# A change to a kernel

A Trainium2 kernel in raw Bass. Each change is traced through the code before it is run; then its result is given, and at the end why.

## The inputs

From the reference program:

~~~python
D_MODEL = 1024
BATCH = 1
SEQ = 1024
DEPTH = 1
DEC_BATCH = 8
DEC_SEQ = 4
PAST_LEN = 4096
PAGE_SIZE = 128
D_CONV = D_MODEL // 2
CONV_WIDTH = 3
N_HEADS = 8
HEAD_DIM = 64
D_ATTN = N_HEADS * HEAD_DIM
Q_BLOCK = 128
FORGET_BIAS_INIT = 3.0
N_MEM = 256
N_XHEADS = 4
XHEAD_DIM = 128
D_XATTN = N_XHEADS * XHEAD_DIM
N_GROUPS = 4
EXPERTS_PER_GROUP = 8
N_EXPERTS = N_GROUPS * EXPERTS_PER_GROUP
TOP_K = 2
D_EXPERT = D_MODEL // 2
ROW_BLOCK = 128
D_IN = 3 * D_CONV + 3 * D_ATTN + N_HEADS + 2 * D_MODEL
RMS_EPS = 1e-6
kernel_name = 'hybrid_conv_fox_hmoe_step'
~~~

The reference program's inputs, by name, type and shape:

~~~text
x_prompt: float32 [1, 1024, 1024]
x_sample: float32 [8, 4, 1024]
cache_k: float32 [1, 320, 128, 8, 64]
cache_v: float32 [1, 320, 128, 8, 64]
cache_logf: float32 [1, 320, 128, 8]
cache_mem_k: float32 [1, 8, 256, 4, 128]
cache_mem_v: float32 [1, 8, 256, 4, 128]
state_conv: float32 [1, 8, 2, 512]
page_table: int32 [8, 32]
mem_prompt: float32 [1, 256, 1024]
norm_mix: float32 [1, 1024]
w_in: float32 [1, 1024, 5128]
b_forget: float32 [1, 8]
conv_w: float32 [1, 3, 512]
conv_b: float32 [1, 512]
w_up_conv: float32 [1, 512, 1024]
w_up_attn: float32 [1, 512, 1024]
w_mix_out: float32 [1, 1024, 1024]
norm_xattn: float32 [1, 1024]
norm_mem: float32 [1, 1024]
w_xq: float32 [1, 1024, 512]
w_xk: float32 [1, 1024, 512]
w_xv: float32 [1, 1024, 512]
w_xo: float32 [1, 512, 1024]
norm_ffn: float32 [1, 1024]
w_router_group: float32 [1, 1024, 4]
w_router_expert: float32 [1, 4, 1024, 8]
w_expert_gate: float32 [1, 32, 1024, 512]
w_expert_up: float32 [1, 32, 1024, 512]
w_expert_down: float32 [1, 32, 512, 1024]
norm_final: float32 [1024]
~~~

## The kernel

This version passes the check below. Parts that the changes do not touch are left out, as marked.

~~~python
from contextlib import ExitStack
import numpy as np
import concourse.bass as bass
from concourse import mybir
F32 = mybir.dt.float32
F32R = mybir.dt.float32r
BF16 = mybir.dt.bfloat16
I32 = mybir.dt.int32
U32 = mybir.dt.uint32
ALU = mybir.AluOpType
ACT = mybir.ActivationFunctionType
AX = mybir.AxisListType.X
# ... lines 13 to 18 left out
NS = DB * DS
NT = SEQ + NS
# ... lines 21 to 23 left out
KC = DC // P
H, HD = 8, 64
DA = H * HD
QH = DS * H
# ... lines 28 to 42 left out
COLS = 3
NC_ = NT // COLS
# ... lines 45 to 48 left out
O_GA = O_FZ + H
# ... lines 50 to 81 left out
        self.full, self.by = full, {"act": by_act, "dve": by_dve}
        self.order, self.index, self.count = [], {}, {"act": 0, "dve": 0}
        self.where, self.before, self.latest, self.turn = [], [], {}, {}
# ... lines 85 to 93 left out
    def bank(self, *tag):
        return self.where[self.index[tag]]
# ... lines 96 to 100 left out
    def made(self, eng, *tag):
        eng.wait_ge(self.full, self.index[tag] + 1)
# ... lines 103 to 105 left out
def build_program(nc, t):
    ctx = ExitStack()
    with ctx:
# ... lines 109 to 130 left out
        convp = new("convp", [P, 4 * KC + 1])
# ... lines 132 to 142 left out
        qs = new("qs", [P, KC, NS])
# ... lines 144 to 169 left out
        wfz = at("wfz", [P, KD, H], w + 8 * 4096)
# ... lines 171 to 173 left out
        lfo = at("lfo", [P, TILES, H], a_o + 16384)
        lf = at("lf", [H, 4, NT], a_u)
        ps = [ctx.enter_context(nc.psum_tensor(f"ps{n}", [P, 1024], F32)) for n in range(4)]
        def bank(n):
            return ps[n // 2][:, (n % 2) * 512:(n % 2) * 512 + 512]
# ... lines 179 to 184 left out
        past = at("past", [P, 2, PAGE * H], w + 3 * 4096)
        after = at("after", [P, 2, H, PAGE], w + 5 * 4096)
        ptot = at("ptot", [P, 2, H], w + 7 * 4096)
# ... lines 188 to 190 left out
        SU = PAGES // 4
        LAG = SU + 2
        NBLK = DA // 32
        kt = [at(f"kt{s}", [P, 4, NBLK, 32], a_ring + 16384 + s * 8192) for s in range(2)]
        kraw = [at(f"kraw{s}", [P, 4, DA], a_o + s * 8192) for s in range(2)]
        VS, MORE_VS = 2, DB * SU - SU - 2
        vpage = [at("vpage0", [P, 4, DA], a_mem), at("vpage1", [P, 4, DA], w + 5 * 4096)] + kraw
        rev = [at(f"rev{p}", [P, SU * PAGE], w + p * 4096) for p in range(2)]
        qgrp = at("qgrp", [P, KC, 2, 2, NS], w + 2 * 4096)
        qblk = [at(f"qblk{p}", [P, 2 * KC, 48], place) for p, place in enumerate((w + 2 * 4096 + 2048, a_gain + 2048))]
# ... lines 201 to 319 left out
        rev_d = nc.dram_tensor("rev_d", (4, H, DB * PAGES * 32), F32, kind="Internal").ap()
        neg_d = nc.dram_tensor("neg_d", (H, NT), F32, kind="Internal").ap()
# ... lines 322 to 327 left out
        tail_got, abs_ready, ln_ready, lf_ready, neg_ready = (
            sem(n) for n in ("tail_got", "abs_ready", "ln_ready", "lf_ready", "neg_ready"))
        stage_stored = [sem(f"stage_stored{p}") for p in range(2)]
        neg_stored, stored = sem("neg_stored"), sem("stored")
        past_in, tables_in, after_ready, rev_stored = (sem(n) for n in ("past_in", "tables_in", "after_ready", "rev_stored"))
# ... lines 333 to 336 left out
        xn_stored, qk_ready, tail_stored = (sem(n) for n in ("xn_stored", "qk_ready", "tail_stored"))
        xn_in = [sem(f"xn_in{n}") for n in range(COLS)]
        k_in = [sem(f"k_in{s}") for s in range(2)]
# ... lines 340 to 345 left out
        kt_ready, st_ready = sem("kt_ready"), sem("st_ready")
# ... lines 347 to 376 left out
        R = Results(sem("result_full"), sem("read_by_act"), sem("read_by_dve"))
        FN = [(f, n) for f in range(KC) for n in range(COLS)]
# ... lines 379 to 384 left out
        for f in range(KC):
            R.add("act", "q", f, COLS - 1)
# ... lines 387 to 390 left out
        for f in range(KC):
            R.add("act", "k", f, COLS - 1)
        R.add("dve", "fz")
        REST = [(f, n) for f in range(KC) for n in range(COLS - 1)]
# ... lines 395 to 402 left out
        UNITS = [(hp, i) for hp in range(H // 2) for i in (0, 7, 1, 6, 2, 5, 3, 4)]
        NU, NSU = len(UNITS), DB * SU
# ... lines 405 to 415 left out
        for n in range(NSU + LAG):
            if n < NSU:
                R.add("act", "sq", n, banks=(5,))
            if 0 < n <= NSU:
# ... lines 420 to 433 left out
            if n == 5:
                R.add("dve", "snew", banks=TURNS)
                R.add("dve", "lf", banks=(0, 1, 4))
# ... lines 437 to 656 left out
        LOADS = {"c0": (conv_columns(0), ("sq", NSU - 1)), "c1": (conv_columns(1), ("po", NU - 1)),
# ... lines 658 to 664 left out
            return 2 if name in ("c0", "c1", "g0", "g1", "g2", "g3") else 1
        def ring_load(sp, name):
            n = RING[name]
            src, after = LOADS[name]
            if after is not None:
                R.made(sp, *after)
            dst = ring[n] if src.shape[1] == KD else ring_xo
            for x in range(ring_parts(name)):
                if ring_parts(name) == 2:
                    sp.dma_start(dst[:, :, x * 256:(x + 1) * 256], src[:, :, x]).then_inc(ring_in[n], 16)
                else:
                    sp.dma_start(dst, src).then_inc(ring_in[n], 16)
        def ring_slot(pe, name):
            n, loaded = RING[name], 0
            for other in RING:
                loaded += ring_parts(other) if RING[other] == n else 0
                if other == name:
                    break
            pe.wait_ge(ring_in[n], 16 * loaded)
            return ring[n]
        def samples(row):
            return row[:, HALO + SEQ:UW].rearrange("p (b s) -> p b s", b=DB)
        def apart(eng):
            eng.sem_inc(passed, 1)
        def unit_pages(eng, n):
            return [eng.value_load(pages[0:1, ds(n * 4 + p, 1)], min_val=0, max_val=N_POOL - 1) for p in range(4)]
        def value_place(n):
            return n % VS if n < MORE_VS else (n - MORE_VS + VS) % 4
        def values_in(n):
            return sum(value_place(m) == value_place(n) for m in range(n))
        def load_keys(eng, n, p, page):
            eng.dma_start(kraw[n % 2][:, p, :], t["cache_k"][ds(page, 1)].rearrange("a s d -> (a s) d")
                          ).then_inc(k_in[n % 2], 16)
        def joined(i):
            return ps[FIN_PE.index(i)][:, :] if i in FIN_PE else resid[:, i, :]
        def memory_rows(h, odd):
            return bank(R.bank("soT", odd)).rearrange("p (h g x) -> p h g x", h=XH, g=DB // 2)[
                :, h, :, odd * 16 + h * DS:odd * 16 + (h + 1) * DS]
        def memory_columns(h, odd):
            return o2T[:, h, SEQ:NT].rearrange("p (g two s) -> p g two s", two=2, s=DS)[:, :, odd, :]
        block = ctx.enter_context(nc.Block())
        @block.sync
        def _(sp):
            def load_x(i):
                sp.dma_start(resid[0:rows_of(i), i, :], t["x"][i * P:i * P + rows_of(i), :]).then_inc(x_in[i], 16)
            load_x(PT), load_x(7)
            sp.dma_start(gain, t["norm_mix"].to_broadcast([P, D])).then_inc(gain_in, 16)
            load_x(6), load_x(5)
            sp.dma_start(consts, t["consts"]).then_inc(consts_in, 16)
            def early_load(slot, c0):
                sp.dma_start(early[slot], w3(t["w_in"], c0 + slot * 256, 256)).then_inc(early_in[slot], 16)
            load_x(4), load_x(3)
            early_load(0, O_Q)
            load_x(2), load_x(1), load_x(0)
            sp.dma_start(pages, t["pages"]).then_inc(tables_in, 16)
            with nc.allow_non_contiguous_dma("page numbers, one per partition"):
                sp.dma_start(pgi, t["pages"].rearrange("a (g p) -> p (a g)", g=2)).then_inc(tables_in, 16)
            sp.dma_start(convp, t["convp"]).then_inc(tables_in, 16)
            early_load(1, O_Q)
            sp.dma_start(early_k, w3(t["w_in"], O_K)).then_inc(early_k_in, 16)
            with nc.allow_non_contiguous_dma("8 columns of w_in"):
                sp.dma_start(wfz, w3(t["w_in"], O_FZ, H)).then_inc(early_k_in, 16)
            sp.wait_ge(tables_in, 48)
            R.read(sp, "nmix", 0, 0), R.read(sp, "nmix", 0, 1)
            def load_unit(n):
                for p, page in enumerate(unit_pages(sp, n)):
                    load_keys(sp, n, p, page)
            def load_rev(b):
                if b >= 2:
                    R.read(sp, "sp", (b - 2) * SU + SU - 1)
                sp.dma_start(rev[b % 2], rev_d.rearrange("g h x -> (g h) x")[:, b * SU * PAGE:(b + 1) * SU * PAGE]
                             .unsqueeze(1).to_broadcast([4 * H, DS, SU * PAGE])).then_inc(rev_in[b % 2], 16)
            def slot_after(k):
                return PROMPT0 + 2 * k * PROMPT_SLOTS // (2 * NU) + 4
            def load_negk(hp):
                for p in range(2):
                    if hp >= 2:
                        k = (hp - 1) * PT - 1
                        R.read(sp, "ps", k, len(chunks(k)) - 1, p)
                    sp.dma_start(negk[hp % 2][p], neg_d[2 * hp + p:2 * hp + p + 1, 0:SEQ].to_broadcast([P, SEQ])
# ... lines 745 to 755 stand in the diff
                    R.made(sp, "q", 1, 1)
                    early_load(0, O_V)
                if n == 8:
                    sp.wait_ge(neg_stored, 16)
                    sp.dma_start(nd, neg_d[:, SEQ:NT].unsqueeze(1).to_broadcast([H, DS, NS])).then_inc(nd_in, 16)
                if n == 9:
                    R.made(sp, "q", 3, 1)
                    early_load(1, O_V)
                if n == 15:
                    R.made(sp, "v", 0, PT - 1)
                    early_load(0, O_K)
                if n == 24:
                    R.made(sp, "v", 1, PT - 1)
                    early_load(1, O_K)
                if n == 27:
                    R.made(sp, "k", 1, 1)
                    load_negk(0)
                if n == 35:
                    R.made(sp, "k", 3, 1)
                    sp.wait_ge(xn_stored, 16)
                    load_negk(1)
                if n == slot_after(PT):
                    load_negk(2)
                if n == slot_after(2 * PT):
                    load_negk(3)
            ring_load(sp, "c0")
            R.made(sp, "po", NU - 1)
            for n in range(COLS):
                sp.dma_start(xnT[:, :, cols_of(n)], xn_d[:, :, cols_of(n)]).then_inc(xn_in[n], 16)
            sp.wait_ge(stage_stored[0], 16 * 5), sp.wait_ge(stage_stored[1], 16 * 4)
            ring_load(sp, "c1")
            sp.dma_start(halo, t["state_conv"]).then_inc(mem_in, 16)
            sp.wait_ge(st_ready, DB)
            sp.dma_start(mem, t["mem_prompt"].rearrange("(i p) d -> p i d", p=P)).then_inc(mem_in, 16)
            R.made(sp, "so", DB - 1)
            sp.wait_ge(v_stored, 32)
            R.read(sp, "pick")
            sp.wait_ge(gain_used, 1)
            sp.dma_start(gain, t["norm_mem"].to_broadcast([P, D])).then_inc(gain_in, 16)
            for name in ("cb", "xk"):
                ring_load(sp, name)
            def load_up_columns(f):
                for x, which in enumerate(("w_up_conv", "w_up_attn")):
                    sp.dma_start(upw[f % 2][:, x], w3(t[which], f * P, P)).then_inc(upw_in[f % 2], 16)
            R.made(sp, "nmem", 1, 1)
            sp.wait_ge(gain_used, 2)
            load_up_columns(0)
            for name in ("xv", "g0", "g1"):
                ring_load(sp, name)
            load_up_columns(1)
            sp.wait_ge(stage_stored[0], 16 * 6), sp.wait_ge(stage_stored[1], 16 * 5)
            for f in range(KD - 1):
                R.made(sp, "yc", f, 1, 1)
                if f in (1, 3, 5):
                    ring_load(sp, ("g2", "g3", "mo0")[f // 2])
                if f + 2 < KD:
                    load_up_columns(f + 2)
            sp.dma_start(gain, t["norm_xattn"].to_broadcast([P, D])).then_inc(gain_in, 16)
            R.made(sp, "p4", KD - 1, 1)
            def load_inputs(i):
                for p in range(2):
                    x0 = (i + p * PAIRS) * P
                    sp.dma_start(xr[p], t["x"][x0:x0 + P, :]).then_inc(xr_in[p], 16)
            load_inputs(0)
            ring_load(sp, "mo1")
            R.made(sp, "yc", KD - 1, 1, 1)
            sp.dma_start(resid[0:NS, PT, :], t["x"][SEQ:NT, :]).then_inc(x_in[PT], 16)
            ring_load(sp, "xo")
            for i in range(1, PAIRS):
                sp.wait_ge(rows_done, 1 + 2 * i)
                load_inputs(i)
            ring_load(sp, "xq")
            sp.dma_start(wr, t["w_router"].rearrange("(k p) n -> p k n", p=P)).then_inc(wr_in, 16)
            R.made(sp, "xq", KC - 1, COLS - 1)
            for b in range(CKS):
                sp.dma_start(ck[b], t["cache_mem_k"][b].rearrange("(i p) d -> p i d", p=P)).then_inc(ck_in[b], 16)
            sp.dma_start(cv, t["cache_mem_v"].rearrange("b (i p) d -> p b i d", p=P)).then_inc(cv_in, 16)
            sp.wait_ge(gain_used, 3)
            sp.dma_start(gain, t["norm_ffn"].to_broadcast([P, D])).then_inc(gain_in, 16)
            for b in range(CKS, DB):
# ... lines 836 to 889 left out
        def _(pe):
# ... lines 891 to 934 left out
            for f in range(KC):
                pe.wait_ge(early_in[f // 2], 16)
                early_product("q", f, COLS - 1, early_columns(f))
                if f == 2:
                    pe.wait_ge(after_ready, TOTALS_READY)
                    for g in range(2):
                        R.pe_free(pe, "later", g)
                        nc.tensor.matmul(bank(R.bank("later", g))[:, 0:H], consts[:, C_PAGES:C_PAGES + P], ptot[:, g, :],
# ... lines 943 to 946 left out
            for f in range(KC):
                early_product("k", f, COLS - 1, early_k[:, :, f * P:(f + 1) * P])
            R.read(pe, "nmix", 0, 0), R.read(pe, "nmix", 0, 1)
            R.pe_free(pe, "fz")
            for k in range(KD):
                for g in range(4):
                    last = nc.tensor.matmul(bank(R.bank("fz"))[g * 32:g * 32 + H, 0:NT // 4], wfz[:, k, :],
# ... lines 954 to 992 left out
            def new_scores():
                pe.wait_ge(qk_ready, 2)
# ... lines 995 to 1001 left out
            def sample_scores(n):
                b = n // SU
                pe.wait_ge(kt_ready, n + 1)
                R.pe_free(pe, "sq", n)
                for x in range(4):
                    first = x // 2 * 16
                    for j in range(KC):
                        last = nc.tensor.matmul(bank(5)[j * 32:(j + 1) * 32, 0:PAGE], qblk[b % 2][:, 2 * j + x % 2, first:first + 32],
                                                kt[n % 2][:, :, 4 * j + x, :], start=x == 0, stop=x == 3)
                last.then_inc(R.full, 1)
            def sort_scores(n):
                R.read(pe, "sq", n)
# ... lines 1014 to 1038 left out
            for n in range(NSU + LAG):
                if n < NSU:
                    sample_scores(n)
                if 0 < n <= NSU:
# ... lines 1043 to 1055 left out
                if n == 5:
                    new_scores()
                    pe.wait_ge(lf_ready, 1)
                    turn(("lf",), lambda b: [(b[0:rows_of(i), i * H:(i + 1) * H], lf[:, 2, i * P:i * P + rows_of(i)])
# ... lines 1060 to 1175 left out
            R.read(pe, "xq", KC - 1, COLS - 1)
# ... lines 1177 to 1455 left out
        def _(act):
# ... lines 1457 to 1484 left out
            for f in range(KC):
                copy_columns("q", f, COLS - 1)
# ... lines 1487 to 1489 left out
            nc.scalar.activation(qs, qT[:, :, SEQ:NT], ACT.Copy).then_inc(qk_ready, 1)
            for f in range(KC):
                copy_columns("k", f, COLS - 1)
            act.drain()
            nc.scalar.activation(ks, kT[:, :, SEQ:NT], ACT.Copy).then_inc(qk_ready, 1)
# ... lines 1495 to 1516 left out
            def copy_scores(n):
                if n >= 2:
                    R.made(act, "sp", n - 2)
                copy(("sq", n), sraw[n % 2], lambda b: b[:, 0:PAGE])
            act.wait_ge(abs_ready, 1)
            nc.scalar.activation(lf[:, 1, :], lf[:, 1, :], ACT.Exp, scale=-1.0)
            act.drain()
            nc.scalar.activation(lf[:, 1, :], lf[:, 1, :], ACT.Ln, bias=1.0).then_inc(ln_ready, 1)
            for n in range(NSU + LAG):
                if n < NSU:
# ... lines 1527 to 1539 left out
                if SU <= n < NSU + SU and n % SU == 0:
# ... lines 1541 to 1709 left out
            expert_odd_y(LAST - 1)
            R.read(act, "db", LAST - 1)
            act.wait_ge(hid_b_ready, LAST)
            act.wait_ge(ya_out[LAST % 2], 16 * (LAST // 2))
            last = act.value_load(nblk[0:1, 1:2], min_val=1, max_val=MAXX + 1)
            with act.Fori(1, n) as j:
                act.wait_ge(more_pe, j * 7 - 5)
                sigmoid_a().then_inc(more_act, 1)
                act.wait_ge(more_pe, j * 7 - 4)
                copy_odd_u().then_inc(more_act, 1)
                act.wait_ge(more_pe, j * 7 - 3)
                copy_hidden_a().then_inc(more_act, 1)
                act.wait_ge(more_dve, j * 4 - 2)
                sigmoid_b().then_inc(more_act, 1)
                act.wait_ge(more_free, j)
                act.wait_ge(more_pe, j * 7 - 2)
                copy_y(y_a[LAST % 2]).then_inc(more_act, 1)
                act.wait_ge(more_pe, j * 7 - 1)
                copy_hidden_b().then_inc(more_act, 1)
                act.wait_ge(more_pe, j * 7)
                copy_odd_y().then_inc(more_act, 1)
                act.wait_ge(more_pe, j * 7 + 1)
                copy_rows(xgT[LAST % 2]).then_inc(more_act, 1)
            nc.scalar.activation(ss[:, 5, :], ss[:, 5, :], ACT.Sqrt)
            act.wait_ge(more_act, last * 8 + 1)
            apart(act)
            for x, i in enumerate(FIN):
                r = rows_of(i)
                if i in FIN_PE:
                    act.wait_ge(fin_joined, FIN_PE.index(i) + 1)
                else:
                    act.wait_ge(summed, FIN_DVE.index(i) + 1)
                nc.scalar.activation(junk[0:r, :], joined(i)[0:r, :], ACT.Square, accum_out=ss[0:r, 4, i:i + 1])
                act.drain()
                nc.scalar.activation(ss[:, 5, i:i + 1], ss[:, 4, i:i + 1], ACT.Sqrt, scale=1.0 / D, bias=epsc).then_inc(fin_root, 1)
        @block.vector
        def _(dve):
            nc.vector.memset(ss, 1.0)
            nc.vector.memset(ones, 1.0)
            nc.vector.memset(epsc, EPS)
            dve.drain()
            dve.sem_inc(made_up, 1)
            def copy_turned_input(x):
                i = MIX_ORDER[x]
                r = rows_of(i)
                R.made(dve, "nmix", i, 1)
                nc.vector.tensor_copy(xnT[:, 4:8, i * P:i * P + r], bank(R.bank("nmix", i, 1)).rearrange(
                    "p (c x) -> p c x", c=4)[:, :, 0:r]).then_inc(R.by["dve"], 1)
            for x in range(TILES):
                for k, (x0, x1) in enumerate(n_mix.parts):
                    if x == x0:
                        n_mix.dve_root(dve, k)
                        dve.wait_ge(gain_in, 16)
                n_mix.dve_scale(dve, x)
                if x >= 2:
                    copy_turned_input(x - 2)
            copy_turned_input(TILES - 2), copy_turned_input(TILES - 1)
            dve.drain()
            dve.sem_inc(gain_used, 1)
            dve.wait_ge(consts_in, 16), dve.wait_ge(tables_in, 48)
            nc.vector.tensor_copy(identb, ident)
            nc.vector.tensor_copy(causalb, consts[:, C_CAUSAL:C_CAUSAL + P])
            nc.vector.memset(onesw, 1.0)
            dve.wait_ge(past_in, 32)
            for g in range(2):
                nc.vector.tensor_reduce(ptot[:, g, :], past[:, g, :].rearrange("p (s h) -> p h s", h=H), AX, ALU.add)
            dve.drain()
            dve.sem_inc(after_ready, 1)
            nc.vector.memset(after[:, :, :, PAGE - 1:PAGE], 0.0)
            for g in range(2):
                for h in range(H):
                    gates = past[:, g, :].rearrange("p (s h) -> p h s", h=H)[:, h, :]
                    nc.vector.tensor_tensor_scan(after[:, g, h, 0:PAGE - 1][:, ::-1],
                                                 ones[:, 0:1].to_broadcast([P, PAGE - 1]), gates[:, 1:PAGE][:, ::-1],
                                                 0.0, ALU.mult, ALU.add)
            dve.drain()
            for g in range(2):
                R.made(dve, "later", g)
                nc.vector.tensor_tensor(after[:, g], after[:, g], bank(R.bank("later", g))[:, 0:H].unsqueeze(2)
                                        .to_broadcast([P, H, PAGE]), ALU.add)
# ... lines 1790 to 1803 stand in the diff
                    nc.vector.tensor_copy(
# ... lines 1805 to 1827 stand in the diff
                    dve.wait_ge(ln_ready, 1)
                    nc.vector.scalar_tensor_tensor(lf[:, 2, :], lf[:, 0, :], 0.0, lf[:, 1, :], ALU.min, ALU.subtract
                                                   ).then_inc(lf_ready, 1)
                    dve.drain()
                elif step == 1:
                    nc.vector.tensor_tensor_scan(lf[:, 1, 0:SEQ], ones[0:H, 0:1].to_broadcast([H, SEQ]), lf[:, 2, 0:SEQ], 0.0,
                                                 ALU.mult, ALU.add)
                    nc.vector.tensor_copy(lf[:, 1, SEQ:NT], lf[:, 2, SEQ:NT])
                    dve.drain()
                elif step == 2:
                    new_sum = lf[:, 1, SEQ:NT].rearrange("p (b s) -> p b s", b=DB)
                    for s in range(1, DS):
                        nc.vector.tensor_tensor(new_sum[:, :, s:s + 1], new_sum[:, :, s:s + 1], new_sum[:, :, s - 1:s],
                                                ALU.add)
                        dve.drain()
                    nc.vector.tensor_scalar(lf[:, 3, :], lf[:, 1, :], -1.0, None, ALU.mult).then_inc(neg_ready, 1)
            def take_new():
                dve.wait_ge(nd_in, 16)
                nc.vector.tensor_tensor(nbias, consts[0:QH, C_MASK:C_MASK + DB * NS].rearrange("p (b s) -> p b s", b=DB),
                                        nd.unsqueeze(1).to_broadcast([QH, DB, NS]), ALU.add)
                dve.drain()
                R.made(dve, "snew")
                nc.vector.tensor_tensor(snew, bank(R.bank("snew"))[0:QH, 0:DB * NS].rearrange("p (b s) -> p b s", b=DB), nbias,
                                        ALU.add).then_inc(R.by["dve"], 1)
                dve.drain()
                nc.vector.tensor_reduce(tops[0:QH, :, SU:SU + 1], snew, AX, ALU.max).then_inc(side_ready, 1)
                R.made(dve, "lf")
                b = bank(R.bank("lf"))
                nc.vector.tensor_copy(lfo[:, 0:PT, :], b[:, 0:PT * H].rearrange("p (i h) -> p i h", i=PT))
                nc.vector.tensor_copy(lfo[0:NS, PT, :], b[0:NS, PT * H:TILES * H]).then_inc(R.by["dve"], 1)
                dve.drain()
            def biased(k, ch):
                c0, c1 = chunks(k)[ch][1:]
                for p in range(2):
                    if k == 0:
                        dve.wait_ge(neg_stored, 16), dve.wait_ge(xn_stored, 16)
                        R.made(dve, "k", KC - 1, 1)
                    if k % PT == 0:
                        dve.wait_ge(negk_in[k // PT % 2][p], 16 * (k // PT // 2 + 1))
                    R.made(dve, "ps", k, ch, p)
                    if k >= 2 and ch == 0:
                        R.made(dve, "pt", k - 2, p, len(turn_groups(k - 2, p)) - 1)
                    nc.vector.tensor_tensor_reduce(out=prob[k % 2][p][:, c0:c1], in0=bank(p)[:, 0:c1 - c0],
                                                   in1=negk[k // PT % 2][p][:, c0:c1], scale=1.0, scalar=-3e38, op0=ALU.add, op1=ALU.max,
                                                   accum_out=ftop[:, k % 2, p, ch:ch + 1]).then_inc(R.by["dve"], 1)
                if ch == len(chunks(k)) - 1:
                    dve.drain()
                    nc.vector.tensor_reduce(fneg[:, k % 2, :], ftop[:, k % 2, :, 0:ch + 1], AX, ALU.max, negate=True
                                            ).then_inc(f_max, 1)
            def invert_sums(k):
                dve.wait_ge(f_exp, 2 * k + 2)
                nc.vector.reciprocal(frec[:, k % 2, :], fsum[:, k % 2, :])
                dve.drain()
                if k:
                    R.made(dve, "po", k - 1)
                for p in range(2):
                    last = nc.vector.tensor_scalar(diag[p], ident, frec[:, k % 2, p:p + 1], None, ALU.mult)
                last.then_inc(f_diag, 1)
            def take_prompt(k):
                hp, i = UNITS[k]
                R.made(dve, "po", k)
                nc.vector.tensor_copy(masked[:, 0:P], bank(4)[:, P:2 * P])
# ... lines 1890 to 1905 stand in the diff
                    dve.wait_ge(rev_in[b % 2], 16 * (b // 2 + 1))
                R.made(dve, "sp", n)
                nc.vector.tensor_tensor_reduce(out=sprob[b % 2][:, u * PAGE:(u + 1) * PAGE], in0=bank(3)[:, 0:PAGE],
                                               in1=rev[b % 2][:, u * PAGE:(u + 1) * PAGE], scale=1.0, scalar=-3e38,
                                               op0=ALU.add, op1=ALU.max, accum_out=tops[:, b, u:u + 1]).then_inc(R.by["dve"], 1)
                if u == SU - 1:
                    dve.drain()
                    for g in range(4):
                        nc.vector.tensor_reduce(crest[:, g:g + 1], tops[g * QH:(g + 1) * QH, b, :], AX, ALU.max)
                    dve.drain()
                    for g in range(4):
                        last = nc.vector.tensor_reduce(negmax[g * QH:(g + 1) * QH, b:b + 1], crest, AX, ALU.max, negate=True)
                    last.then_inc(s_max, 1)
            def turn_sample_probs(b):
                dve.wait_ge(s_exp, 3 * b + 3)
                if b:
                    dve.wait_ge(v_used, b * SU)
                flat = sprobT.rearrange("p u x -> p (u x)")
                nc.vector.transpose(flat, sprob[b % 2])
                nc.vector.transpose(pnewT[b % 2], pnew[b % 2]).then_inc(st_ready, 1)
            def mask_own(b):
                R.made(dve, "so", b)
                dve.drain()
                nc.vector.tensor_tensor(masked, bank(6), consts[:, C_DIAG:C_DIAG + DA], ALU.mult).then_inc(R.by["dve"], 1)
# ... lines 1930 to 1936 stand in the diff
                if n % SU == 0 and n + SU < NSU:
                    spread_queries(n // SU + 1)
                if n == PROMPT0 - 1:
                    biased(0, 0)
                if n == END:
                    take_prompt(NU - 1)
                if n < 3:
                    take_forget(n)
                for k, p in halves(n):
                    if p == 0 and k:
                        take_prompt(k - 1)
                    if k + 1 < NU and p < len(chunks(k + 1)):
                        biased(k + 1, p)
                    if p == 1:
                        invert_sums(k)
                if n == 5:
                    take_new()
                if SU < n < NSU + SU and n % SU == 1:
                    turn_sample_probs(n // SU - 1)
                turn_keys(n + 2)
                if n > 2 * SU and n % SU == 1:
                    mask_own(n // SU - 2)
            nc.vector.tensor_reduce(total, sums, AX, ALU.add)
            dve.drain()
            for g in range(4):
                nc.vector.tensor_copy(gathered[:, g, :], total[g * QH:(g + 1) * QH, :])
            dve.drain()
            nc.vector.tensor_reduce(whole, gathered.rearrange("p g b -> p b g"), AX, ALU.add)
            dve.drain()
            nc.vector.reciprocal(whole, whole)
            dve.drain()
            for g in range(4):
                nc.vector.tensor_copy(part[g * QH:(g + 1) * QH, :], whole)
            dve.drain()
            nc.vector.tensor_tensor(pick, consts[:, C_SAME:C_SAME + QH].unsqueeze(1).to_broadcast([P, DB, QH]),
                                    part.unsqueeze(2).to_broadcast([P, DB, QH]), ALU.mult).then_inc(side_ready, 1)
            near, far = slice(0, HT), slice(HT, NT)
            def input_differences(q):
                c, n, f = slice(q * QT, (q + 1) * QT), quarter(0, q), quarter(1, q)
                nc.vector.tensor_tensor(diff3[:, :, c], xnT[:, HK:KD, f], xnT[:, 0:HK, f], ALU.subtract)
                dve.drain()
                nc.vector.tensor_tensor(sum2[:, :, c], diff3[:, :, c], xnT[:, 0:HK, n], ALU.add).then_inc(diffs_ready, 1)
                if q == 0:
                    conv_sums("c0", 0, 0)
                nc.vector.tensor_tensor(xnT[:, 0:HK, f], xnT[:, 0:HK, f], xnT[:, 0:HK, n], ALU.subtract)
                dve.drain()
                nc.vector.tensor_tensor(diff4[:, :, c], xnT[:, HK:KD, n], sum2[:, :, c], ALU.subtract).then_inc(diffs_ready, 1)
            def conv_sums(ring_name, f, n):
                ring_slot(dve, ring_name)
                if n >= 2:
                    R.made(dve, "c3", n - 2, 1)
                slot = column_pair(ring_name, f)
                left, right, low_b, high_b = slot[:, 0:HK, 0], slot[:, HK:KD, 0], slot[:, 0:HK, 1], slot[:, HK:KD, 1]
                minus, less, rest = conv_sum[n % 2]
                nc.vector.tensor_tensor(minus, left, low_b, ALU.subtract)
                nc.vector.tensor_tensor(low_b, low_b, high_b, ALU.add)
                dve.drain()
                nc.vector.tensor_tensor(less, low_b, left, ALU.subtract)
                dve.drain()
                nc.vector.tensor_tensor(rest, right, less, ALU.subtract).then_inc(wsum_ready, 1)
            def conv_joins(name, f, q, near_out, far_out):
                def joined_with(m, dst, other):
                    R.made(dve, name + m, f, q)
                    return nc.vector.tensor_tensor(dst, bank(R.bank(name + m, f, q))[:, 0:QT], other, ALU.add)
                dve.drain()
                R.read(dve, name + "1", f, q)
                joined_with("2", first_c, kept_c).then_inc(R.by["dve"], 1)
                joined_with("6", six_c, kept_c).then_inc(R.by["dve"], 1)
                dve.drain()
                joined_with("7", second_c, six_c).then_inc(R.by["dve"], 1)
                joined_with("5", last_c, six_c)
                dve.drain()
                joined_with("5", six_c, second_c).then_inc(R.by["dve"], 1)
                joined_with("4", second_c, second_c).then_inc(R.by["dve"], 1)
                dve.drain()
                near_out(first_c, second_c)
                joined_with("3", last_c, last_c)
                dve.drain()
                far_out(last_c, six_c).then_inc(R.by["dve"], 1)
            def weigh_convolution(c):
                dve.drain()
                for j in range(3):
                    tap = convp[:, j * KC + c:j * KC + c + 1]
                    for u, y in ((uT[:, c, j:j + SEQ], cyT[:, c, 0:SEQ]),
                                 (samples(uT[:, c, :])[:, :, j:j + DS],
                                  cyT[:, c, SEQ:NT].rearrange("p (b s) -> p b s", b=DB))):
                        if j == 0:
                            nc.vector.tensor_scalar(y, u, tap, convp[:, 3 * KC + c:3 * KC + c + 1], ALU.mult, ALU.add)
# ... lines 2025 to 2028 left out
            for n in range(COLS):
# ... lines 2030 to 2204 left out
            R.read(dve, "xq", KC - 1, COLS - 1)
# ... lines 2206 to 2531 left out
        def _(pool):
# ... lines 2533 to 2542 left out
            for half in range(2):
                for g in range(4):
                    pool.dma_start(rev_d[g].rearrange("h (x s) -> x h s", s=32)[half * P:(half + 1) * P],
                                   after[:, half, :, g * 32:(g + 1) * 32]).then_inc(rev_stored, 16)
            def load_values(n):
                if values_in(n):
                    pool.wait_ge(v_used, max(m for m in range(n) if value_place(m) == value_place(n)) + 1)
                elif n >= VS:
                    pool.wait_ge(kt_ready, NSU - 1 + n - MORE_VS)
# ... lines 2552 to 2554 left out
            pool.wait_ge(rev_stored, 16 * 8)
# ... lines 2556 to 2558 left out
            pool.dma_start(neg_d, lf[:, 3, :]).then_inc(neg_stored, 16)
            R.read(pool, "lf")
            store(t["lf_prompt"].rearrange("(i p) h -> p i h", p=P), lfo[:, 0:PT, :])
            store(t["lf_sample"], lfo[0:NS, PT, :])
            for n in range(VS, NSU):
# ... lines 2564 to 2656 left out
_OUTS = [("y_prompt", (SEQ, D), (1, SEQ, D)), ("y_sample", (NS, D), (DB, DS, D)),
         ("conv_prompt", (2, DC), (1, 1, 2, DC)), ("k_prompt", (SEQ, DA), (1, 1, SEQ, H, HD)),
         ("v_prompt", (SEQ, DA), (1, 1, SEQ, H, HD)), ("lf_prompt", (SEQ, H), (1, 1, SEQ, H)),
         ("mk_prompt", (NMEM, XH * XD), (1, 1, NMEM, XH, XD)), ("mv_prompt", (NMEM, XH * XD), (1, 1, NMEM, XH, XD)),
         ("conv_sample", (DB * 2, DC), (1, DB, 2, DC)), ("k_sample", (NS, DA), (1, DB, DS, H, HD)),
         ("v_sample", (NS, DA), (1, DB, DS, H, HD)), ("lf_sample", (NS, H), (1, DB, DS, H))]
def lay_out(a):
# ... lines 2664 to 2666 left out
    for k in ("cache_k", "cache_v"):
        out[k] = a[k].reshape(-1, PAGE, H * HD)
    out["cache_logf"] = a["cache_logf"].reshape(-1, PAGE * H)
# ... lines 2670 to 2680 left out
    convp = np.zeros((P, 4 * KC + 1), np.float32)
    convp[:, :3 * KC] = a["conv_w"][0].reshape(3, KC, P).transpose(2, 0, 1).reshape(P, 3 * KC)
    convp[:, 3 * KC:4 * KC] = a["conv_b"][0].reshape(KC, P).T
    convp[:H, 4 * KC] = a["b_forget"][0]
    out["convp"] = convp
# ... lines 2686 to 2699 left out
~~~

## The check

Each version is built for the chip and then run in the instruction-level simulator with its race detector on. The run must end, and the outputs must be finite and agree with the reference within bounds. A version can fail by a data race, a semaphore race, a deadlock, NaN or inf, wrong values, a read of memory that it has not written, or a refusal by the build. The simulator fills memory that was never written with NaN and refuses most reads of bytes that still belong to an earlier tile. The race detector takes semaphore waits and drains, with what follows from them, as order. Queue order serves between TensorE's matmuls and transposes, except in the row-tile case below; on another engine it does not order a compute instruction's write after an earlier compute instruction's read, whatever the distance. It also counts as data races, when nothing orders them, two engines on one PSUM bank and 32-partition quadrant, reads included; two matmuls from different row tiles of one tiling mode into one bank and quadrant; and two Pool instructions in which different Q7 cores both read or both write the same 16 partitions, the cores being counted from each operand's start partition. A wait on an engine's compute instruction covers its earlier compute instructions. Most reads of SBUF or PSUM bytes last written under another tensor's name are refused, padding included.

## Change 1, to the kernel above

~~~diff
--- before.py
+++ after.py
@@ -745,11 +745,12 @@
                                  ).then_inc(negk_in[hp % 2][p], 16)
             load_unit(0), load_unit(1)
             sp.dma_start(xn_d, xnT).then_inc(xn_stored, 16)
-            sp.wait_ge(rev_stored, 16 * 8)
-            load_rev(0)
             for n in range(2, NSU):
                 sp.wait_ge(kt_ready, n - 1)
                 load_unit(n)
+                if n == 3:
+                    sp.wait_ge(rev_stored, 16 * 8)
+                    load_rev(0)
                 if n % SU == 6 and n < (DB - 1) * SU:
                     load_rev(n // SU + 1)
                 if n == 7:
@@ -1790,14 +1791,6 @@
             dve.drain()
             dve.sem_inc(R.by["dve"], 2)
             dve.sem_inc(after_ready, 1)
-            R.made(dve, "fz")
-            for g in range(4):
-                last = nc.vector.tensor_scalar(lf[:, 0, g * NT // 4:(g + 1) * NT // 4], bank(R.bank("fz"))[g * 32:g * 32 + H, 0:NT // 4],
-                                               convp[0:H, 4 * KC:4 * KC + 1], None, ALU.add)
-            last.then_inc(R.by["dve"], 1)
-            dve.drain()
-            nc.vector.scalar_tensor_tensor(lf[:, 1, :], lf[:, 0, :], -1.0, lf[:, 0, :], ALU.mult, ALU.max
-                                           ).then_inc(abs_ready, 1)
             def spread_queries(b):
                 for g in range(4):
                     rows = slice(g * 32, (g + 1) * 32)
@@ -1805,23 +1798,44 @@
                         qblk[b % 2].rearrange("p e (x q g) -> p e x q g", x=3, g=4)[rows, :, 0:3:2, :, g],
                         qgrp[rows, :, :, :, b * DS:(b + 1) * DS].rearrange("p j e x q -> p (j e) x q"))
                 dve.drain()
+            def turn_keys(n):
+                if n >= NSU:
+                    return
+                dve.wait_ge(k_in[n % 2], 64 * (n // 2 + 1))
+                if n >= 2:
+                    R.made(dve, "sq", n - 2)
+                for x in range(2):
+                    last = nc.vector.transpose(kt[n % 2].rearrange("p c e s -> p (c e s)")[:, x * 1024:(x + 1) * 1024],
+                                               kraw[n % 2].rearrange("p c d -> p (c d)")[:, x * 1024:(x + 1) * 1024])
+                last.then_inc(kt_ready, 1)
+            for p in range(2):
+                nc.vector.memset(qblk[p], 0.0)
+            dve.wait_ge(qk_ready, 1)
+            for g in range(4):
+                for r in range(4):
+                    nc.vector.tensor_copy(qgrp[g * 32:(g + 1) * 32, :, r % 2, r // 2, :], qs[r * 32:(r + 1) * 32])
+            dve.drain()
+            spread_queries(0)
+            R.made(dve, "k", KC - 1, COLS - 1)
+            turn_keys(0), turn_keys(1)
+            R.made(dve, "fz")
+            for g in range(4):
+                last = nc.vector.tensor_scalar(lf[:, 0, g * NT // 4:(g + 1) * NT // 4], bank(R.bank("fz"))[g * 32:g * 32 + H, 0:NT // 4],
+                                               convp[0:H, 4 * KC:4 * KC + 1], None, ALU.add)
+            last.then_inc(R.by["dve"], 1)
+            dve.drain()
+            nc.vector.scalar_tensor_tensor(lf[:, 1, :], lf[:, 0, :], -1.0, lf[:, 0, :], ALU.mult, ALU.max
+                                           ).then_inc(abs_ready, 1)
             nc.vector.memset(qnew, 0.0)
             nc.vector.memset(tops, NEG)
-            for p in range(2):
-                nc.vector.memset(qblk[p], 0.0)
             nc.vector.memset(sums, 0.0)
             dve.drain()
-            dve.wait_ge(qk_ready, 1)
             for c in range(KC):
                 for half in range(2):
                     rows, at_ = slice(half * HD, (half + 1) * HD), (2 * c + half) * DS
                     nc.vector.tensor_copy(qnew[rows, c, :, at_:at_ + DS],
                                           qs[rows, c, :].rearrange("p (b q) -> p b q", b=DB))
-            for g in range(4):
-                for r in range(4):
-                    nc.vector.tensor_copy(qgrp[g * 32:(g + 1) * 32, :, r % 2, r // 2, :], qs[r * 32:(r + 1) * 32])
-            dve.drain()
-            spread_queries(0)
+            dve.drain()
             dve.sem_inc(side_ready, 1)
             def take_forget(step):
                 if step == 0:
@@ -1890,16 +1904,6 @@
                 dve.drain()
                 nc.vector.tensor_tensor(oT[:, hp, i * P:(i + 1) * P], bank(4)[:, 0:P], masked[:, 0:P], ALU.mult
                                         ).then_inc(R.by["dve"], 1)
-            def turn_keys(n):
-                if n >= NSU:
-                    return
-                dve.wait_ge(k_in[n % 2], 64 * (n // 2 + 1))
-                if n >= 2:
-                    R.made(dve, "sq", n - 2)
-                for x in range(2):
-                    last = nc.vector.transpose(kt[n % 2].rearrange("p c e s -> p (c e s)")[:, x * 1024:(x + 1) * 1024],
-                                               kraw[n % 2].rearrange("p c d -> p (c d)")[:, x * 1024:(x + 1) * 1024])
-                last.then_inc(kt_ready, 1)
             def join_scores(n):
                 b, u = n // SU, n % SU
                 if u == 0:
@@ -1930,7 +1934,6 @@
                 dve.drain()
                 last = nc.vector.tensor_reduce(own[:, b, :], masked.rearrange("p (h d) -> p d h", h=H), AX, ALU.add)
                 dve.drain()
-            turn_keys(0), turn_keys(1)
             for n in range(NSU + LAG):
                 if 0 < n <= NSU:
                     join_scores(n - 1)
~~~

### Trace

1. Hunks in diff order.
   - Sync: the `rev_stored` wait of 128 and `load_rev(0)` move from before the unit loop to trip n = 3, behind `load_unit(3)`. This touches `rev[0]` and `rev_in[0]`.
   - Vector, fz: the `lf[:, 0]`, `lf[:, 1]` block moves below the new key turns (`R.by["dve"]`, `abs_ready`).
   - Vector: `turn_keys` is defined earlier. The memsets of `qblk`, the `qk_ready` wait, the `qgrp` copies and `spread_queries(0)` come first. A wait for the last early k result follows, then `turn_keys(0), turn_keys(1)`.
   - Vector: the `qnew` copies get their own drain before `side_ready`. The old definition and the old prologue call go.

2. Can the sync queue stall at n = 3? Trip 2 waits `kt_ready` 1 and trip 3 waits 2. Both increments come from prologue turns 0 and 1, which need only `k_in` = 64 per slot, and `load_unit(0), load_unit(1)` precede the loop. The Pool stores that raise `rev_stored` to 128 read `after`, which Vector finishes before the turns. `join_scores(0)` waits `rev_in[0]` in Vector trip n = 1. By then units 0 and 1 are turned, so sync can reach `load_rev(0)` without the join.

3. Does a late `load_rev(0)` meet different bytes? `SU` is used as 8 pages, so `rev[0]` is 8·128·4 = 4096 bytes at `w`. `qgrp` starts at `w + 8192`, and `past` at `w + 12288`. The DMA is later than before, and its order after all eight stores remains. `load_rev(1)` stays at n = 6, after it.

4. Are Vector's early waits satisfiable? `qk_ready` 1 comes from ACT after the q copies. PE's q work at f = 2 needs `after_ready` and "later", and Vector has already supplied the totals and released "later" with `sem_inc(R.by["dve"], 2)`. The k result is issued by PE before "fz", with ACT the registered reader. PE's k products therefore never need the fz release. PE may then wait for that release on a later bank, but Vector needs only `k_in` and finished k work before giving it. No cycle appears.

5. Is `kt` written over weights still being read? `kt` occupies `a_ring + 16384` to `a_ring + 32768`. Formerly `R.made(dve, "fz")` preceded it; now `R.made(dve, "k", KC - 1, COLS - 1)` does. PE's instructions between the two read `wfz` (`w + 8 * 4096`) and an operand whose line is cut off. Matmuls complete in program order, by the Trainium skill's TensorE page, so the k wait covers all q and k reads. The placements of `early`, `early_k` and `xnT` are left out. Nevertheless `early[0]` and `early[1]` are reloaded in the loop while `kt` is live, and `xnT` is not rewritten until later; no printed operand of fz lies in `kt`.

6. `qblk[0]`: 8·48·4 = 1536 bytes at `w + 10240`, ending at `w + 11776`; `qgrp` is 4·4·32·4 = 2048 bytes ending where it starts. Is memset against spread ordered on Vector? The sequence is memset, qgrp copies, `dve.drain()`, then `spread_queries(0)`: the drain orders both the memset and the qgrp reads. `qblk[1]` lies in the gain area, whose Vector users were drained before `gain_used`. The memset no longer follows fz, yet the printed PE fz weight lies elsewhere.

7. Does PE read complete queries and keys? `sample_scores(0)` waits `kt_ready` 1. `spread_queries(0)` ends with a drain before turn 0, and the increment sits on the second transpose. For n = 1 it is 2. The middle trip Vector n = 5 calls `turn_keys(7)`, which waits `k_in[1]` = 256 and "sq" 5; the final calls return at n ≥ `NSU`.

8. Could `kraw` be overwritten? `load_unit(2)` waits `kt_ready` 1 and `load_unit(3)` waits 2: both transposes of the slot are done. Slots cover `a_o` to `a_o + 16384`; `lfo` begins there and is untouched.

9. What about `qnew`, `tops` and `sums`, now behind the early `kt_ready` increments? Memsets, drain, copies, drain, then `side_ready`. `new_scores` runs at n = 5, after `kt_ready` 6, whose turn is in the Vector loop and behind those drains. The `tops` joins also come later. Score sums by ACT follow `s_max`, produced later still.

10. The counter `R.by["dve"]` keeps its order: "later" twice, fz, then joins. The turns add nothing to it. `lf[:, 0]` is drained before `abs_ready`'s instruction, and ACT's Exp and Ln wait for it. `side_ready` keeps its increments and order.

11. Forecast: the riskiest new access is the `kt` write ahead of fz, closed by the new k wait for the printed operands, with the hidden placements leaving some doubt. No printed line yields a race, a cycle or stale data, so a pass is expected.

Verdict before the run: it passes the check (chance of passing: 86 in 100).

### Result

The version passed the check. It also gave the right result on a Trainium2 chip.

## Why change 1 passed

A near version failed with a data race:

~~~text
RaceCondition: Single-core race (core 0)
WRITE(kt0_117) without proper synchronization with prior op READ(early_k_116) which is PE instruction #107, but this WRITE is only synchronized with PE instructions through #106.
Prior Instruction I-4541 :  PE Matmult wait:S[read_by_act]>=10 out=[dt.float32@ps0_set:[[1024, 128], [1, 352]]] in=[dt.float32@xnT_68_set+704:[[8448, 128], [1, 352]], dt.float32@early_k_116_set:[[4096, 128], [1, 128]]] start_tensor_calc=True stop_tensor_calc=False tile_size=(128, 128) tile_position=(0, 0) 
[cut]
~~~

From that version to this one:

~~~diff
--- before.py
+++ after.py
@@ -1817,4 +1817,5 @@
             dve.drain()
             spread_queries(0)
+            R.made(dve, "k", KC - 1, COLS - 1)
             turn_keys(0), turn_keys(1)
             R.made(dve, "fz")
~~~

The easiest place to break is `turn_keys(0)`. It writes `kt0` over bytes that PE reads as `early_k`, and the change puts it ahead of `R.made(dve, "fz")`. Before the change that wait came first and covered the k products, which PE issues before fz.

Vector's other printed waits here are too weak. `dve.wait_ge(qk_ready, 1)` follows ACT's q copies and says nothing of k, and `k_in` counts only DMAs. The new `R.made(dve, "k", KC - 1, COLS - 1)` waits for PE's last early k result. By the check's rule a wait on an engine's compute instruction covers its earlier compute instructions, so every `early_k` read has ended. The Trainium skill's TensorE page likewise has matmuls complete in program order.

The near version lacks only this line. Its message names WRITE(kt0_117) against READ(early_k_116) of PE instruction #107, with Vector synchronized only through #106. That matmul reads `xnT` at +704, which is 2 × 352, and `early_k` from offset 0, so it opens the f = 0 k group.

The wait makes no cycle. PE issues the k products before `R.pe_free(pe, "fz")`, and the "later" reads were already released by `dve.sem_inc(R.by["dve"], 2)`. Sync gets `kt_ready` 1 and 2 from the prologue turns, so it reaches `load_rev(0)` without `join_scores(0)`.

The trace in hindsight. The forecast was right. Step 5 decided it: the k wait covers the q and k reads, and fz's printed weight `wfz` lies elsewhere.

Step 2 is false in "which need only `k_in` = 64 per slot": the prologue turns also stand behind `qk_ready` ≥ 1 and the k result. Step 4 is false in "Vector needs only `k_in` and finished k work before giving it": releasing fz also needs `qk_ready` ≥ 1 and the "fz" result. Neither adds a cycle.

Step 5 rested on left-out placements. The near run settles that `kt0` overlaps `early_k`, and the pass settles that fz's cut operand was no fault in the check. The trace called the `kt` write its riskiest access, without establishing that overlap.

To carry over. When a write into reused bytes moves ahead of a wait, list every earlier reader of those bytes that the wait covered, and check that a wait or an explicit drain that covers each of them still precedes the write.
